# A change to a kernel

A Trainium2 kernel in Tile for eight cores. Each change is traced through the code before it is run; then its result is given, and at the end why.

## The inputs

From the reference program:

~~~python
D_MODEL = 1024
BATCH = 1
SEQ = 512
DEPTH = 2
P_DIM = 256
N_EVEN = (DEPTH + 1) // 2
N_ODD = DEPTH // 2
EPS = 1e-6
A_HEADS = 8
A_HEAD_DIM = 128
A_WIDTH = A_HEADS * A_HEAD_DIM
A_CHUNK = 64
B_HEADS = 16
B_HEAD_DIM = 64
B_WIDTH = B_HEADS * B_HEAD_DIM
B_RANK_W = 64
B_RANK_A = 64
B_LN_EPS = 64e-5
RW_SLAB = 3 * B_WIDTH + B_RANK_W + B_RANK_A
EV_WIDTH = A_WIDTH + B_WIDTH
EV_IN = 3 * A_WIDTH + RW_SLAB + EV_WIDTH
C_HEADS = 8
C_HEAD_DIM = 64
C_WIDTH = C_HEADS * C_HEAD_DIM
C_BLOCK = 256
C_TOPK = 3
C_QCHUNK = 16
D_BLOCKS = 8
D_BLOCK_DIM = 128
D_WIDTH = D_BLOCKS * D_BLOCK_DIM
D_CONV = 4
LRU_C = 8.0
OD_WIDTH = C_WIDTH + D_WIDTH
OD_IN = 3 * C_WIDTH + D_WIDTH + OD_WIDTH
kernel_name = 'hybrid_hgrn2_rwkv7_moba_rglru_trunk'
~~~

The reference program's inputs, by name, type and shape, before any split over the cores:

~~~text
x: bfloat16 [1, 512, 1024]
p: bfloat16 [2, 1, 512, 256]
ev_norm: bfloat16 [1, 1024]
ev_w_in: bfloat16 [1, 1024, 8320]
ev_w_out: bfloat16 [1, 2048, 1024]
hg_lb_logits: bfloat16 [1, 1024]
hg_norm: bfloat16 [1, 1024]
rw_mu: bfloat16 [1, 3200]
rw_w0: bfloat16 [1, 1024]
rw_w2: bfloat16 [1, 64, 1024]
rw_a0: bfloat16 [1, 1024]
rw_a2: bfloat16 [1, 64, 1024]
rw_k_k: bfloat16 [1, 1024]
rw_k_a: bfloat16 [1, 1024]
rw_r_k: bfloat16 [1, 1024]
rw_ln_g: bfloat16 [1, 1024]
rw_ln_b: bfloat16 [1, 1024]
od_norm: bfloat16 [1, 1024]
od_w_in: bfloat16 [1, 1024, 4096]
od_w_out: bfloat16 [1, 1536, 1024]
lru_conv_w: bfloat16 [1, 4, 1024]
lru_conv_b: bfloat16 [1, 1024]
lru_wa: bfloat16 [1, 8, 128, 128]
lru_ba: bfloat16 [1, 1024]
lru_wx: bfloat16 [1, 8, 128, 128]
lru_bx: bfloat16 [1, 1024]
lru_lambda: bfloat16 [1, 1024]
ple_proj: bfloat16 [2, 256, 1024]
ple_gate: bfloat16 [2, 1024, 1024]
ple_norm: bfloat16 [2, 1024]
final_norm: bfloat16 [1024]
~~~

## The kernel

This version passes the check below. Parts that the changes do not touch are left out, as marked.

~~~python
import math
import numpy as np
import ml_dtypes
import concourse.bass as bass
from concourse import mybir
F32 = mybir.dt.float32
BF = mybir.dt.bfloat16
A = mybir.AluOpType
AF = mybir.ActivationFunctionType
AX = mybir.AxisListType
ET = mybir.EngineType
CORES = ("core_a", "core_b", "hbm")
GROUPS = [list(range(8))]
DEC = math.exp(-0.5)
C0 = 0.5 * 64 * DEC
SET_LN = "natural_log_exp_and_others"
SET_TH = "exp_and_others"
def input_shard_spec():
    last = (None, CORES)
    return {
        "p": (None, None, CORES, None),
        "hg_norm": last,
        "rw_w0": last,
        "rw_w2": (None, None, CORES),
        "rw_a0": last,
        "rw_a2": (None, None, CORES),
        "rw_k_k": last,
        "rw_k_a": last,
        "rw_r_k": last,
        "rw_ln_g": last,
        "rw_ln_b": last,
        "lru_conv_w": (None, None, CORES),
        "lru_conv_b": last,
        "lru_wa": (None, CORES, None, None),
        "lru_ba": last,
        "lru_wx": (None, CORES, None, None),
        "lru_bx": last,
        "lru_lambda": last,
    }
def _consts():
    p = np.arange(128)[:, None]
    parts = {}
    j = np.arange(128)[None, :]
    parts["ident"] = (p == j) * 1.0
    parts["bd64"] = (p // 64 == j // 64) / 64.0
    parts["on128"] = np.ones((128, 128)) / 128.0
    parts["neg"] = np.where(j > p, 1e30, 0.0)
    t = np.arange(64)[None, :]
    q = p % 64
    parts["i64"] = (q == t) * 1.0
    parts["c64"] = (q == t) * 1.0 - 1.0 / 64
    parts["strict"] = (q < t) * 1.0
    parts["incl"] = (q <= t) * 1.0
    for l in range(6):
        h = 1 << l
        parts["lm%d" % l] = ((q // (2 * h) == t // (2 * h)) & ((q // h) % 2 == 0) & ((t // h) % 2 == 1)) * 1.0
    parts["hm0"] = (q == t) * 1.0
    for l in range(6):
        h = 1 << l
        parts["hm%d" % (l + 1)] = ((q // (2 * h) == t // (2 * h)) & ((q // h) % 2 == 0) & ((t // h) % 2 == 1)) * 1.0
    off, o = {}, 0
    for n, v in parts.items():
        off[n] = (o, v.shape[1])
        o += v.shape[1]
    arr = np.concatenate([np.asarray(v, np.float32) for v in parts.values()], 1).astype(ml_dtypes.bfloat16)
    return arr, off
def kernel(tc, ins, outs):
    nc = tc.nc
    V, S, G = nc.vector, nc.scalar, nc.gpsimd
    out = outs[0]
    carr, coff = _consts()
    pid = nc.partition_id()
    ctab = nc.inline_tensor(carr, name="ctab")
    pair_np = ((np.arange(128)[:, None] % 64) == (np.arange(128)[None, :] % 64)).astype(np.float32) / 1024.0
    pair_np = np.concatenate([pair_np, np.eye(128, dtype=np.float32)], 1)
    ptab = nc.inline_tensor(pair_np, name="ptab")
    phase = {"load": None, "tanh": [], "ln": []}
    NOSYNC = mybir.DependencyInfo(mybir.DependencyClass.NoSync, mybir.DependencyReason.DATA)
    SYNC = mybir.DependencyInfo(mybir.DependencyClass.Sync, mybir.DependencyReason.DATA)
    def table(name):
        i = S.preload_act_table_set(name)
        for o in phase["tanh"]:
            tc.add_manual_dep(i.ins, o.ins.name, NOSYNC, reason="table order")
        phase["tanh"] = []
        if phase["load"] is not None:
            tc.add_manual_dep(i.ins, phase["load"].ins.name, NOSYNC, reason="table order")
        phase["load"] = i
    def act(o, i, f, **kw):
        r = S.activation(o, i, f, **kw)
        if f in (AF.Tanh, AF.Ln, AF.Exp):
            tc.add_manual_dep(r.ins, phase["load"].ins.name, NOSYNC, reason="table order")
            phase["tanh"].append(r)
        return r
    def after(b, a):
        tc.add_manual_dep(b.ins, a.ins.name, NOSYNC, reason="order")
    def chain(*ops):
        ops = [o for o in ops if o is not None]
        for a, b in zip(ops, ops[1:]):
            after(b, a)
    class Ordered:
        on, last = False, None
        def matmul(self, *a, **kw):
            return self.add(nc.tensor.matmul(*a, **kw))
        def transpose(self, *a, **kw):
            return self.add(nc.tensor.transpose(*a, **kw))
        def add(self, i):
            if self.on and self.last is not None:
                after(i, self.last)
            self.last = i
            return i
    T = Ordered()
    import contextlib
    es = contextlib.ExitStack()
    with es:
        cp = es.enter_context(tc.sbuf_pool(name="const", bufs=1))
        pp = es.enter_context(tc.psum_pool(name="ps", bufs=1))
        PB = {"z": 2, "r": 4, "h": 2}
        def psum(name, dt=F32, n=512, tag="r"):
            return pp.tile([128, n], dt, name=name, tag=tag, bufs=PB[tag])
        CB = cp.tile([128, carr.shape[1]], BF, name="CB")
        pairi = cp.tile([128, 256], F32, name="pairi")
        pair, ident32 = pairi[:, 0:128], pairi[:, 128:256]
        vrowA = cp.tile([8, 128], BF, name="vrowA")
        vrow1 = cp.tile([7, 128], BF, name="vrow1")
        vrow2 = cp.tile([5, 128], BF, name="vrow2")
        vrowC = cp.tile([8, 128], BF, name="vrowC")
        vcolA = cp.tile([128, 8], F32, name="vcolA")
        vcolC = cp.tile([128, 8], F32, name="vcolC")
        vcol = cp.tile([128, 28], F32, name="vcol")
        aux = cp.tile([128, 16], F32, name="aux")
        rmask = cp.tile([128, 512], F32, name="rmask")
        w2a2 = cp.tile([128, 128], BF, name="w2a2")
        wax = cp.tile([128, 2, 128], BF, name="wax")
        wout = cp.tile([128, 16, 1024], BF, name="wout")
        pgate = [cp.tile([128, 8, 1024], BF, name="pgate0")]
        pproj = [cp.tile([128, 2, 1024], BF, name="pproj%d" % i) for i in range(2)]
        pin = cp.tile([64, 2, 256], BF, name="pin")
        xmy = cp.tile([128, 512], BF, name="xmy")
        gains = cp.tile([128, 4, 512], BF, name="gains")
        odw = cp.tile([128, 8, 512], BF, name="odw")
        bdrk = cp.tile([128, 128], BF, name="bdrk")
        pp5 = [cp.tile([128, 512], BF, name="pp5_%d" % i) for i in range(2)]
        def cst(n):
            o, w = coff[n]
            return CB[:, o:o + w]
        ident = cst("ident")
        i64 = cst("i64")
        l0 = contextlib.ExitStack()
        lp = l0.enter_context(tc.sbuf_pool(name="l0", bufs=1))
        def t_(name, dt=BF, n=512, tag=None, bufs=None):
            kw = {}
            if tag:
                kw = dict(tag=tag, bufs=bufs)
            return lp.tile([128, n], dt, name=name, **kw)
        xt = [lp.tile([128, 1024], BF, name="xt%d" % i, tag="xt", bufs=4) for i in range(4)]
        win = lp.tile([128, 9, 8, 128], BF, name="win")
        hT = lp.tile([128, 8, 512], BF, name="hT")
        x0 = ins["x"][0]
        SP = nc.sync
        wv = ins["ev_w_in"][0].rearrange("(k p) n -> p k n", p=128)
        off = {"q": 0, "f": 1024, "i": 2048, "r": 3072, "k": 4096, "v": 5120, "ga": 6272, "gb": 7296}
        order = ["lr", "k", "r", "v", "q", "gb", "ga", "f", "i"]
        slot = {n: i for i, n in enumerate(order)}
        rows1 = ["rw_w0", "rw_a0", "rw_k_k"]
        rows2 = ["hg_norm", "rw_k_a", "rw_r_k", "rw_ln_g", "rw_ln_b"]
        mu = ins["rw_mu"][0:1]
        def wload(n):
            if n == "lr":
                src = wv[:, :, 6144:6272]
            else:
                src = wv[:, :, bass.ds(pid * 128 + off[n], 128)]
            SP.dma_start(out=win[:, slot[n]], in_=src)
        def xload(i):
            SP.dma_start(out=xt[i][:], in_=x0[i * 128:(i + 1) * 128, :])
        def row(t, i, n):
            SP.dma_start(out=t[i:i + 1, :], in_=ins[n][0:1, :])
        xload(0)
        SP.dma_start(out=CB[:, 0:128], in_=ctab[:, 0:128])
        xload(1)
        SP.dma_start(out=vrowA[:], in_=ins["ev_norm"][0].rearrange("(k p) -> k p", p=128))
        xload(2)
        SP.dma_start(out=vrow1[0:3, :], in_=mu[0, 0:3072].rearrange("(s n) -> s n", s=3)[:, bass.ds(pid * 128, 128)])
        xload(3)
        wload("f")
        SP.dma_start(out=vrow1[3:4, :], in_=mu[:, 3072:3200])
        row(vrow1, 4, "rw_w0")
        row(vrow1, 5, "rw_a0")
        wload("lr")
        row(vrow1, 6, "rw_k_k")
        SP.dma_start(out=w2a2[0:64, :], in_=ins["rw_w2"][0])
        SP.dma_start(out=w2a2[64:128, :], in_=ins["rw_a2"][0])
        wload("k")
        row(vrow2, 0, "hg_norm")
        row(vrow2, 1, "rw_k_a")
        row(vrow2, 2, "rw_r_k")
        wload("r")
        row(vrow2, 3, "rw_ln_g")
        row(vrow2, 4, "rw_ln_b")
        wload("v")
        wload("q")
        SP.dma_start(out=CB[:, 128:], in_=ctab[:, 128:])
        for n in ["i", "gb", "ga"]:
            wload(n)
        for i, n in enumerate(["lru_conv_b", "lru_ba", "lru_bx", "lru_lambda"]):
            SP.dma_start(out=vrowC[i:i + 1, :], in_=ins[n][0:1, :])
        SP.dma_start(out=vrowC[4:8, :], in_=ins["lru_conv_w"][0])
        table(SET_LN)
        wrm = lp.tile([128, 512], BF, name="wrm", tag="th", bufs=2)
# ... lines 209 to 220 left out
        AT = lp.tile([128, 4, 128], BF, name="AT")
        G.memset(AT[:], 0.0)
        Ep = lp.tile([128, 8, 66], BF, name="Ep")
        G.memset(Ep[:, :, 1:2], math.exp(C0))
        def vload(rows, n, colt, name):
            ps_v = psum(name, BF, 1024, tag="r")
            T.transpose(ps_v[:, 0:n], rows[:], ident[0:n, 0:n])
            V.tensor_copy(colt[:, 0:n], ps_v[:, 0:n])
        sq = lp.tile([128, 1024], BF, name="sq", tag="D", bufs=3)
        ss = lp.tile([128, 4], F32, name="ss")
        lnx = lp.tile([128, 4], F32, name="lnx")
        rsx = lp.tile([128, 4], F32, name="rsx")
        ssb = lp.tile([128, 2], F32, name="ssb")
# ... lines 234 to 236 left out
        for i in range(4):
            sqv = lp.tile([128, 1024], BF, name="sqv", tag="D", bufs=3)
# ... lines 239 to 250 left out
            for _ in range(2):
                w = T.matmul(wz[:], lhsT=wrm[:, 0:128], rhs=wrm[:], start=True, stop=True)
                tc.add_manual_dep(w.ins, e.ins.name, SYNC, reason="keep warm")
# ... lines 254 to 264 left out
        vcol2 = cp.tile([128, 8], F32, name="vcol2")
# ... lines 266 to 268 left out
        dv = cp.tile([128, 16], F32, name="dv")
        V.tensor_scalar(dv[:, 0:4], vcol[:, 0:4], -1.0, 1.0, A.mult, A.add)
        V.tensor_scalar(dv[:, 4:6], vcol[:, 4:6], 0.5, None, A.mult)
        def zblock(n, tag="z"):
            ps = psum("z_" + n, tag=tag)
            for k in range(8):
                T.matmul(ps[:], lhsT=win[:, slot[n], k], rhs=hT[:, k], start=(k == 0), stop=(k == 7))
            return ps
        def zmix(n, mi, pool=False):
            ps = zblock(n)
            m = t_("mx_" + n)
            act(m[:], ps[:], AF.Identity, scale=dv[:, mi:mi + 1])
            if pool:
                m2 = t_("my", tag="th", bufs=2)
                act(m2[:, 0:511], ps[:, 0:511], AF.Identity, scale=vcol[:, mi:1 + mi])
                G.tensor_tensor(m[:, 1:], m[:, 1:], m2[:, 0:511], A.add)
            else:
                V.scalar_tensor_tensor(m[:, 1:], ps[:, 0:511], vcol[:, mi:1 + mi], m[:, 1:], A.mult, A.add)
            return m
        c8 = lambda ap: ap.rearrange("p (c t) -> p c t", t=64)
        hs = [slice(0, 64), slice(64, 128)]
        def cb(n):
            return cst(n).unsqueeze(1).to_broadcast([128, 8, 64])
        def ch(t):
            return lambda s, c: t[s, c * 64:c * 64 + 64]
        def ck(n):
            return lambda s, c: cst(n)[s, :]
        def mm16(ps, l, r):
            for c in range(8):
                for s in hs:
                    T.matmul(c8(ps[:])[s, c, :], lhsT=l(s, c), rhs=r(s, c), start=True, stop=True)
        def mmterms(dst, cs, terms):
            n = len(terms)
            for i, (l, r) in enumerate(terms):
                for ci, c in enumerate(cs):
                    for s in hs:
                        T.matmul(dst(s, c), lhsT=l(s, c), rhs=r(s, c), start=(i == 0 and ci == 0), stop=(i == n - 1), skip_group_check=True)
        zf = zblock("f", "h")
        nabs = t_("nabs", F32, tag="fa", bufs=2)
# ... lines 308 to 315 left out
        LR = zmix("lr", 3)
# ... lines 317 to 329 left out
        K = zmix("k", 1)
        R = zmix("r", 0, True)
        vload(vrow2, 5, vcol2, "ps_vB2")
        Em = t_("Em")
        Wc = lp.tile([128, 8], F32, name="Wc")
# ... lines 335 to 338 left out
        r = V.tensor_scalar(kk[:], K[:], col["rw_k_k"], None, A.mult)
        after(r, scanG)
        kk2 = t_("kk2")
        G.tensor_tensor(kk2[:], kk[:], kk[:], A.mult)
# ... lines 343 to 345 left out
        def q_fill(a, b):
            for k in range(a, b):
                T.matmul(zq[:], lhsT=win[:, slot["q"], k], rhs=hT[:, k], start=(k == 0), stop=(k == 7))
# ... lines 349 to 353 left out
        n2 = lp.tile([128, 8], F32, name="n2")
# ... lines 355 to 370 left out
        LT = t_("LT")
# ... lines 372 to 392 left out
        mI = lp.tile([128, 8, 64], BF, name="mI")
# ... lines 394 to 411 left out
        ov = ins["od_w_in"][0].rearrange("(k p) n -> p k n", p=128)
        for (o, n, src) in [(0, 64, pid * 64), (64, 64, pid * 64 + 2560), (128, 64, pid * 64 + 512), (192, 64, pid * 64 + 1024),
                            (256, 128, pid * 128 + 1536), (384, 128, pid * 128 + 3072)]:
            nc.sync.dma_start(out=odw[:, :, o:o + n], in_=ov[:, :, bass.ds(src, n)])
        nc.sync.dma_start(out=wax[:, 0], in_=ins["lru_wa"][0, 0])
        nc.sync.dma_start(out=wax[:, 1], in_=ins["lru_wx"][0, 0])
# ... lines 418 to 421 left out
        ngm = lp.tile([128, 1], F32, name="ngm")
        QK = {}
        def level(l):
# ... lines 425 to 431 left out
            else:
                D = lp.tile([128, 512], F32, name="D", bufs=3)
# ... lines 434 to 436 left out
                if l < 5:
                    after(d, btI)
                e1.tensor_tensor(v4(D)[:, :, 0, :], v4(Hh)[:, :, 0, :], ref, A.add)
                r = act(q[:], D[:], AF.Exp)
# ... lines 441 to 448 left out
        def psi_fill(n):
            for _ in range(n):
                i, k = psis.pop(0)
                T.matmul(psi[:, i * 128:(i + 1) * 128], lhsT=hT[:, k, i * 128:(i + 1) * 128], rhs=win[:, slot["i"], k], start=(k == 0), stop=(k == 7))
        Vi = t_("Vi")
        Vt, AK, RB, RK, Kt, Bn, bon = [t_(n) for n in ["Vt", "AK", "RB", "RK", "Kt", "Bn", "bon"]]
        AR = lp.tile([128, 8, 128], BF, name="AR")
        def prod(name, l, r):
            ps = psum(name, tag="z")
            mm16(ps, l, r)
            return ps
        def u_V():
            S.copy(Vt[:], prod("psV", ch(Vv), ck("c64"))[:])
        def u_At():
            S.copy(AR[:, :, 0:64], c8(prod("psAt", ch(at), ck("i64"))[:]))
        def u_AK():
            V.tensor_tensor(c8(AK[:]), c8(prod("psAK", ch(kt), ch(at))[:]), cb("strict"), A.mult)
        def u_Kt():
            S.copy(Kt[:], prod("psKt", ch(kt), ck("i64"))[:])
        def u_RB():
            ps = psum("psRB", tag="r")
            mm16(ps, ch(bt), ch(rt))
            S.copy(RB[:], ps[:])
            G.tensor_tensor(c8(RB[:]), c8(RB[:]), mI[:], A.mult)
        def u_Bt():
            V.tensor_tensor(c8(Bn[:]), c8(prod("psBt", ch(bt), ck("i64"))[:]), n2b, A.mult)
        def u_R2():
            S.copy(AR[:, :, 64:128], c8(prod("psR2", ch(AK), ch(Vt))[:]))
        def u_RK():
            ps = psum("psRK", tag="r")
            mm16(ps, ch(kt), ch(rt))
            S.copy(RK[:], ps[:])
            G.tensor_tensor(c8(RK[:]), c8(RK[:]), cb("incl"), A.mult)
        def u_bo():
            V.tensor_scalar(bdrk[:], cst("bd64"), col["rw_r_k"], 32.0, A.mult, A.mult)
            ps = psum("psbo", tag="r")
            T.matmul(ps[:], lhsT=bdrk[:], rhs=rkp[:], start=True, stop=True)
            S.copy(bon[:], ps[:])
            G.tensor_tensor(bon[:], bon[:], Vv[:], A.mult)
            G.tensor_scalar(bon[:], bon[:], dv[:, 9:10], None, A.add)
            G.tensor_tensor(bon[:], bon[:], sg["gb"][:], A.mult)
        pcs = {}
        def u_pc(lis):
            lev = [(kb, qs), (kb, q1)] + [(QK[l], QK[l]) for l in range(1, 6) if l in QK]
            for li in lis:
                if li % 2 == 0:
                    pcs[li // 2] = psum("pc%d" % (li // 2), tag="h")
                kl, ql = lev[li]
                for c in range(4):
                    for g in range(2):
                        b = slice(c * 128 + g * 64, c * 128 + g * 64 + 64)
                        T.matmul(pcv(li)[g * 64:g * 64 + 64, c, :], lhsT=kl[:, b], rhs=ql[:, b], start=True, stop=True, tile_position=(0, g * 64))
        def pcv(li):
            return pcs[li // 2][:].rearrange("p (l c t) -> p l c t", c=4, t=64)[:, li % 2]
# ... lines 503 to 505 left out
            def unit(k):
                def f():
                    if k == 0:
                        box[0] = psum("z_" + n, tag=tag)
                    zg = box[0]
                    T.matmul(zg[:], lhsT=win[:, slot[n], k], rhs=hT[:, k], start=(k == 0), stop=(k == 7))
                    if k == 7:
                        th = t_("th" + n, tag="th", bufs=2)
                        act(th[:], zg[:], AF.Tanh, scale=0.5)
                        sg[n] = t_("sg" + n)
                        V.scalar_tensor_tensor(sg[n][:], th[:], 1.0, zg[:], A.add, A.mult)
                return f
# ... lines 518 to 520 left out
        def gfill(n):
            for _ in range(n):
                gatemm.pop(0)()
        def fill():
            if fillers:
                fillers.pop(0)()
        HC = [range(0, 4), range(4, 8)]
        def hdst(ps):
            return lambda s, c: ps[s, (c % 4) * 64:(c % 4) * 64 + 64]
        def hmm(name, hf, terms):
            ps = psum(name, tag="r")
            mmterms(hdst(ps), HC[hf], terms)
            return ps
        def hsl(t, hf):
            return t[:, hf * 256:hf * 256 + 256]
        def evac(dst, ps, hf):
            return S.copy(hsl(dst, hf), ps[:, 0:256])
        def evac_id(dst, ps, hf):
            return V.tensor_tensor(c8(hsl(dst, hf)), c8(ps[:, 0:256]), i64.unsqueeze(1).to_broadcast([128, 4, 64]), A.add)
        psi_fill(32)
        X = t_("X0", tag="X", bufs=2)
        Y = t_("Y0", tag="Y", bufs=2)
# ... lines 543 to 545 left out
        for o in lateops:
            after(o, xI)
        V.tensor_tensor(c8(Y[:]), c8(LTl[0][:]), cb("i64"), A.add)
        act(Vi[:], psi[:], AF.Copy, scale=0.5)
        gate = None
        for l in range(1, 6):
            P = t_("P%d" % l, tag="P", bufs=2)
# ... lines 553 to 570 left out
            if l == 4:
                for ll in (5, 6, 7):
                    r = level(ll)
                    tc.add_manual_dep(r.ins, gate.ins.name, NOSYNC, reason="order")
            for ll in {1: (1, 2, 8), 2: (3, 4)}.get(l, ()):
                level(ll)
            X, Y = Xn, Yn
# ... lines 578 to 580 left out
        Z = lp.tile([128, 8, 128], BF, name="Z")
# ... lines 582 to 598 left out
        St = lp.tile([128, 8, 64], BF, name="St")
        def st_scale(c):
            return V.tensor_scalar(St[:, c + 1], c8(psN[:])[:, c], Wc[:, c:c + 1], None, A.mult)
        def st_mm(c):
            for s in hs:
                T.matmul(c8(psN[:])[s, c], lhsT=ch(Mc)(s, c), rhs=St[s, c], start=False, stop=True, skip_group_check=True)
        def st_y(c):
            for s in hs:
                T.matmul(c8(psYo[:])[s, c], lhsT=St[s, c], rhs=ch(Rq)(s, c), start=False, stop=True, skip_group_check=True)
        st0 = st_scale(0)
        am = lp.tile([128, 7, 4, 64], BF, name="am")
        o6 = coff["hm0"][0]
        def mask(pi):
            n = 1 if pi == 3 else 2
            raw = t_("raw", tag="P", bufs=2)
            S.copy(raw[:, 0:256 * n], pcs[pi][:, 0:256 * n])
            m = CB[:, o6 + 128 * pi:o6 + 128 * pi + 64 * n].rearrange("p (l t) -> p l t", t=64).unsqueeze(2).to_broadcast([128, n, 4, 64])
            V.tensor_tensor(am[:, 2 * pi:2 * pi + n], raw[:, 0:256 * n].rearrange("p (l c t) -> p l c t", l=n, t=64), m, A.mult)
# ... lines 617 to 667 left out
        p9 = psum("p9", tag="h")
        for c in range(2):
            T.matmul(p9[:, c * 256:(c + 1) * 256], lhsT=QK[8][:, c * 128:(c + 1) * 128], rhs=QK[8][:, 256:512], start=True, stop=True)
        A9 = t_("A9")
        S.copy(A9[:], p9[:])
        st_y(6)
        st_y(7)
        po = psum("po", tag="h")
        vi = lambda c: Vi[:, c * 128:(c + 1) * 128]
        mmo = [(po[:, c * 128:(c + 1) * 128], vi(c), AT[:, c]) for c in range(4)]
        mmo += [(po[:, 128:256], vi(0), A8[:, 0:128]), (po[:, 384:512], vi(2), A8[:, 128:256])]
        mmo += [(po[:, 256:512], vi(c), A9[:, c * 256:(c + 1) * 256]) for c in range(2)]
        for i, (o_, l_, r_) in enumerate(mmo):
            T.matmul(o_, lhsT=l_, rhs=r_, start=(i == 0), stop=(i == len(mmo) - 1), skip_group_check=True)
        def headnorm(pso, mat, eps, name):
            s2 = t_("s2" + name, tag="P", bufs=2)
            act(s2[:], pso[:], AF.Square)
            ps = psum("psn" + name, tag=("h" if name == "a" else "r"))
            T.matmul(ps[:], lhsT=mat, rhs=s2[:], start=True, stop=True)
            r = t_("rs" + name, tag="X", bufs=2)
            act(lnr[name][:], ps[:], AF.Ln, bias=eps)
            act(r[:], lnr[name][:], AF.Exp, scale=-0.5)
            y = t_("yn" + name)
            V.tensor_tensor(y[:], pso[:], sgn[name][:], A.mult)
            V.tensor_tensor(y[:], y[:], r[:], A.mult)
            return y
        lnr = {n: t_("lnr" + n, F32, tag="fa", bufs=2) for n in "ba"}
        sgn = {n: t_("sgn" + n) for n in "ba"}
        V.tensor_scalar(sgn["a"][:], sg["ga"][:], dv[:, 10:11], None, A.mult)
        V.tensor_scalar(sgn["b"][:], sg["gb"][:], dv[:, 8:9], None, A.mult)
        rcvA = cp.tile([128, 8, 64], BF, name="rcvA")
        rcvB = cp.tile([128, 8, 64], BF, name="rcvB")
        def a2a(rcv, y):
            with tc.collective(replica_groups=GROUPS, shared_outs=[rcv[:]], sems=1) as cc:
                (recv,) = cc.sems
                inc = cc.remote_dma_broadcast_einops(rcv[:], y, remote_sem=recv, rearrange="R p S f -> S p R f")
                cc.wait_inc(recv, 16, acquire=[rcv[:]])
        table(SET_LN)
        ya = headnorm(po, cst("on128"), aux[:, 3:4], "a")
        a2a(rcvA, ya[:].rearrange("p (s f) -> p s f", s=8))
        yb = headnorm(psYo, cst("bd64"), aux[:, 2:3], "b")
        ybI = V.tensor_tensor(yb[:], yb[:], bon[:], A.add)
        a2a(rcvB, yb[:].rearrange("p (s f) -> p s f", s=8))
        def warm(n, dep=None):
            ps = psum("warm2")
            for _ in range(n):
                w = T.matmul(ps[:], lhsT=ident, rhs=wout[:, 0, 0:512], start=True, stop=True)
                if dep is not None:
                    tc.add_manual_dep(w.ins, dep.ins.name, SYNC, reason="keep warm")
        ps1 = [psum("psx1a", tag="z"), psum("psx1b", tag="h")]
        ws = [slice(0, 256), slice(256, 512)]
        for c in range(2):
            T.matmul(ps1[c][:, 0:256], lhsT=ident, rhs=xmy[:, ws[c]], start=True, stop=False, skip_group_check=True)
        vload(vrowC, 8, vcolC, "ps_vC")
        def proj(i):
            pT = cp.tile([128, 2, 64], BF, name="pT%d" % i)
            pst = psum("pst", BF, 1024, tag="r")
            for k in range(2):
                T.transpose(pst[:, k * 64:k * 64 + 64], pin[:, i, k * 128:(k + 1) * 128], ident[0:64, 0:64])
            V.tensor_copy(pT[:].rearrange("p k t -> p (k t)"), pst[:, 0:128])
            ps = psum("pspp", tag="r")
            for h in range(2):
                for k in range(2):
                    T.matmul(ps[64 * h:64 * h + 64, :], lhsT=pT[:, k], rhs=pproj[i][:, k, 512 * h:512 * h + 512], start=(k == 0), stop=(k == 1), tile_position=(0, 64 * h))
            after(V.tensor_scalar(pp5[i][:], ps[:], 0.5, None, A.mult), ybI)
        proj(0)
        warm(3)
        V.tensor_scalar(dv[:, 12:14], vcolC[:, 1:3], 0.5, None, A.mult)
        sp = cp.tile([128, 3], F32, name="sp")
        ea = cp.tile([128, 1], F32, name="ea")
        act(ea[:], col["lam"], AF.Abs)
        act(ea[:], ea[:], AF.Exp, scale=-1.0)
        act(ea[:], ea[:], AF.Ln, bias=aux[:, 4:5])
        V.tensor_scalar(sp[:, 1:2], col["lam"], -1.0, 0.0, A.mult, A.max)
        V.tensor_scalar(sp[:, 0:1], ea[:], sp[:, 1:2], 4.0, A.add, A.mult)
        V.tensor_scalar(sp[:, 2:3], sp[:, 0:1], -1.0, None, A.mult)
        dcw = cp.tile([128, 4, 128], BF, name="dcw")
        for j in range(4):
            G.tensor_scalar(dcw[:, j], ident, col["cw%d" % j], None, A.mult)
        def half(ps, c, rcv, ow, rows, last, ranks=range(8)):
            w0 = None
            for r in ranks:
                for h in range(2):
                    o = 512 * h + 256 * c
                    w = T.matmul(ps[c][64 * h:64 * h + 64, 0:256], lhsT=rcv[rows, r], rhs=ow[rows, r, o:o + 256],
                                 start=False, stop=(last and r == 7), tile_position=(rows.start, 64 * h), skip_group_check=True)
                    w0 = w0 or w
            return w0
        ALL = slice(0, 128)
        for c in range(2):
            half(ps1, c, rcvA, wout[:, 0:8], ALL, False)
        gate_w = half(ps1, 0, rcvB, wout[:, 8:16], ALL, True)
        half(ps1, 1, rcvB, wout[:, 8:16], ALL, True, range(5))
        l0.close()
        lp = es.enter_context(tc.sbuf_pool(name="l1", bufs=1, reuse_waits="tile"))
        def t2(name, dt=BF, n=512, tag=None):
            if tag:
                return lp.tile([128, n], dt, name=name, tag=tag, bufs=1)
            return lp.tile([128, n], dt, name=name)
        owD = lp.tile([128, 8, 1024], BF, name="owD")
        owC = lp.tile([128, 8, 1024], BF, name="owC")
        pgate.append(lp.tile([128, 8, 1024], BF, name="pgate1"))
        def late(o, i, g):
            d = nc.sync.dma_start(out=o, in_=i)
            tc.add_manual_dep(d.ins, g.ins.name, SYNC, reason="late weights")
        late(owD[:], ins["od_w_out"][0][512:1536].rearrange("(k p) n -> p k n", p=128), gate_w)
        def gated(x, i, name, rest):
            xg = t2("xg" + name, tag="xg")
            s1 = lp.tile([128, 2], F32, name="s1" + name)
            sq = t2("sq" + name, tag="sq")
            r1 = lp.tile([128, 1], F32, name="r1" + name)
            r2 = lp.tile([128, 2], F32, name="r2" + name)
            xT = [lp.tile([128, 2, 2, 64], BF, name="xT%s%d" % (name, c)) for c in range(2)]
            xq = t2("xq" + name, F32)
            th = t2("th" + name)
            def stage(c):
                xI = V.scalar_tensor_tensor(xg[:, ws[c]], x[c][:, 0:256], 0.5, gains[:, 2 * i, ws[c]], A.mult, A.mult)
                after(act(sq[:, ws[c]], x[c][:, 0:256], AF.Square, accum_out=s1[:, c:c + 1]), xI)
                pt = psum("pt%s%d" % (name, c), BF, 1024)
                for j in range(2):
                    T.transpose(pt[:, j * 128:(j + 1) * 128], xg[:, (2 * c + j) * 128:(2 * c + j + 1) * 128], ident)
                return pt
            def evac(c, pt):
                return V.tensor_copy(xT[c][:].rearrange("p j h t -> p (j h t)"), pt[:, 0:256])
            pg = [psum("pg%s%d" % (name, c)) for c in range(2)]
            def unit(c, jj):
                for hh in range(2):
                    for j in range(2):
                        for h in range(2):
                            o = 512 * h + 256 * c
                            T.matmul(pg[c][64 * h:64 * h + 64, 0:256], lhsT=xT[jj][:, j, hh], rhs=pgate[i][:, hh * 4 + 2 * jj + j, o:o + 256],
                                     start=(jj == 0 and hh == 0 and j == 0), stop=(jj == 1 and hh == 1 and j == 1), tile_position=(0, 64 * h))
            pt = stage(0)
            rest()
            evac(0, pt)
            unit(0, 0)
            pt = stage(1)
            eI = evac(1, pt)
            pr = psum("pr" + name)
            T.matmul(pr[:, 0:2], lhsT=pair, rhs=s1[:], start=True, stop=True)
            V.scalar_tensor_tensor(r2[:], pr[:, 0:2], 1.0, aux[:, 8:10], A.mult, A.add, accum_out=r1[:])
            G.tensor_tensor(r1[:], r1[:], aux[:, 7:8], A.pow)
            unit(1, 0)
            unit(0, 1)
            unit(1, 1)
            for c in range(2):
                after(V.tensor_tensor(xq[:, ws[c]], x[c][:, 0:256], pp5[i][:, ws[c]], A.add), eI)
            for c in range(2):
                act(th[:, ws[c]], pg[c][:, 0:256], AF.Tanh, scale=r1[:])
            table(SET_LN)
            return xq, th
        def finish(xq, th, i, name):
            s1 = lp.tile([128, 2], F32, name="s1" + name)
            tm = t2("tm" + name)
            sq = t2("sq" + name, tag="sq")
            order = [[], []]
            for c in range(2):
                order[c].append(V.tensor_tensor(tm[:, ws[c]], th[:, ws[c]], pp5[i][:, ws[c]], A.mult))
                order[c].append(V.tensor_tensor(xq[:, ws[c]], xq[:, ws[c]], tm[:, ws[c]], A.add))
                prev = V.scalar_tensor_tensor(sq[:, ws[c]], xq[:, ws[c]], 1.0, xq[:, ws[c]], A.mult, A.mult, accum_out=s1[:, c:c + 1])
                order[c].append(prev)
            (ta, xa, sa), (tb, xb, sb) = order
            chain(ta, xa, tb, sa, xb, sb)
            return s1, prev
        table(SET_TH)
        x2, th2 = gated(ps1, 0, "p0", lambda: half(ps1, 1, rcvB, wout[:, 8:16], ALL, True, range(5, 8)))
        xg = t2("xgh", tag="xg")
        ppg = t2("ppg")
        V.tensor_tensor(ppg[:], pp5[0][:], gains[:, 1], A.mult)
        xqg = t2("xqg")
        V.tensor_tensor(xqg[:], x2[:], gains[:, 1], A.mult)
        s1, sqI = finish(x2, th2, 0, "h2")
        for c, e in enumerate([G, V]):
            o = e.tensor_tensor(xg[:, ws[c]], th2[:, ws[c]], ppg[:, ws[c]], A.mult)
            if c:
                after(o, sqI)
            e.tensor_tensor(xg[:, ws[c]], xg[:, ws[c]], xqg[:, ws[c]], A.add)
        psb = psum("psb")
        for c in range(2):
            T.matmul(psb[:, 0:64], lhsT=s1[:, c:c + 1].to_broadcast([128, 128]), rhs=pair[:, 0:64], start=(c == 0), stop=(c == 1))
        pt = psum("ptTh2", BF, 1024)
        for j in range(4):
            T.transpose(pt[:, j * 128:(j + 1) * 128], xg[:, j * 128:(j + 1) * 128], ident)
        warm(4)
        rb = lp.tile([128, 64], F32, name="rb")
        act(rb[:], psb[:, 0:64], AF.Ln, bias=aux[:, 3:4])
        act(rb[:], rb[:], AF.Exp, scale=-0.5)
        rbb = rb[:].unsqueeze(1).to_broadcast([128, 4, 64])
        ptv = pt[:, 0:512].rearrange("p (j h t) -> p h j t", h=2, t=64)
        h2 = [lp.tile([128, 4, 64], BF, name="h2_%d" % h) for h in range(2)]
        hA = [lp.tile([128, 8, 4, 64], BF, name="hA%d" % h) for h in range(2)]
        for h in range(2):
            hI = V.tensor_tensor(h2[h][:], ptv[:, h], rbb, A.mult)
        table(SET_TH)
        with tc.collective(replica_groups=GROUPS, shared_outs=[hA[0][:], hA[1][:]], sems=2) as cc:
            for h in range(2):
                cc.remote_dma_broadcast_einops(hA[h][:].rearrange("p r j t -> p r (j t)"), h2[h][:].rearrange("p j t -> p (j t)"), remote_sem=cc.sems[h], repeat="R p f -> S p R f")
            for h in range(2):
                cc.wait_inc(cc.sems[h], 16, acquire=[hA[h][:]])
        proj(1)
        pz = {}
        zo = {"d": (256, "z"), "gd": (384, "z"), "qg": (0, "h"), "kv": (128, "h")}
        def zodd(n, hh):
            o, tag = zo[n]
            if hh == 0:
                pz[n] = psum("zo" + n, tag=tag)
            for j in range(4):
                m = T.matmul(pz[n][:].rearrange("p (r t) -> p r t", t=64), lhsT=odw[:, hh * 4 + j, o:o + 128], rhs=hA[hh][:, :, j, :],
                             start=(hh == 0 and j == 0), stop=(hh == 1 and j == 3), skip_group_check=True)
            return m
        zodd("d", 0)
        zodd("gd", 0)
        gate_z = zodd("d", 1)
        late(pgate[1][:], ins["ple_gate"][1].rearrange("(k p) n -> p k n", p=128), gate_z)
        late(owC[64:128], ins["od_w_out"][0][0:512].rearrange("(k p) n -> p k n", p=64), gate_z)
        xp = lp.tile([128, 516], BF, name="xp")
        V.memset(xp[:, 0:4], 0.0)
        S.copy(xp[:, 4:516], pz["d"][:])
        zodd("gd", 1)
        psx = psum("psxc")
        for j in range(4):
            T.matmul(psx[:], lhsT=dcw[:, j], rhs=xp[:, 1 + j:513 + j], start=(j == 0), stop=(j == 3))
        xc = t2("xc")
        act(xc[:], psx[:], AF.Identity, bias=col["conv_b"])
        zodd("qg", 0)
        psr = psum("psr")
        psg = psum("psg")
        T.matmul(psr[:], lhsT=wax[:, 0], rhs=xc[:], start=True, stop=True)
        T.matmul(psg[:], lhsT=wax[:, 1], rhs=xc[:], start=True, stop=True)
        thr = t2("thr", F32)
        thi = t2("thi", F32)
        thd = t2("thd")
        gd = t2("gd")
        thdI = act(thd[:], pz["gd"][:], AF.Tanh, scale=0.5)
        thrI = act(thr[:], psr[:], AF.Tanh, scale=0.5, bias=dv[:, 12:13])
        av = t2("av", F32)
        tt = t2("tt", F32)
        ttI = act(tt[:], thr[:], AF.Tanh, scale=sp[:, 0:1], bias=sp[:, 0:1])
        avI = act(av[:], thr[:], AF.Exp, scale=sp[:, 2:3], bias=sp[:, 2:3])
        thiI = act(thi[:], psg[:], AF.Tanh, scale=0.5, bias=dv[:, 13:14])
        zodd("qg", 1)
        zodd("kv", 0)
        zodd("kv", 1)
        zqg, zkv = pz["qg"], pz["kv"]
        gdI = V.scalar_tensor_tensor(gd[:], thd[:], 1.0, pz["gd"][:], A.add, A.mult)
        qT = lp.tile([64, 512], BF, name="qT")
        qI = V.tensor_scalar(qT[:], zqg[0:64, :], -0.125, None, A.mult)
        a2 = t2("a2", F32)
        aI = V.tensor_tensor(a2[:], av[:], av[:], A.mult)
        a2I = V.scalar_tensor_tensor(a2[:], a2[:], 1.0, tt[:], A.add, A.mult)
        kT = lp.tile([64, 512], BF, name="kT")
        kI = V.tensor_copy(kT[:], zkv[0:64, :])
        gc = lp.tile([128, 512], BF, name="gc")
        thc = lp.tile([128, 512], BF, name="thc")
        thcI = act(thc[64:128, :], zqg[64:128, :], AF.Tanh, scale=0.5)
        gcI = V.scalar_tensor_tensor(gc[64:128, :], thc[64:128, :], 1.0, zqg[64:128, :], A.add, A.mult)
        table(SET_LN)
        lnI = act(a2[:], a2[:], AF.Ln, bias=aux[:, 6:7])
        exI = act(a2[:], a2[:], AF.Exp, scale=0.5)
        ix = t2("ix", F32)
        G.tensor_scalar(ix[:], thi[:], 1.0, None, A.add)
        G.tensor_tensor(ix[:], ix[:], xc[:], A.mult)
        ps3 = [psum("ps3a", tag="z"), psum("ps3b", tag="z")]
        mx = lp.tile([128, 4], F32, name="mx")
        rsum = lp.tile([128, 4], F32, name="rsum")
        Pm = lp.tile([128, 4, 512], BF, name="Pm")
        vt = lp.tile([128, 4, 64], BF, name="vt")
        vfm = lp.tile([128, 512], BF, name="vfm")
        mI_, pI, rI, nI = [], [], [], []
        for i in (3, 2, 1, 0):
            w = (i + 1) * 128
            pss = psum("pss")
            if i:
                T.matmul(pss[:, 0:i * 128], lhsT=qT[:, i * 128:w], rhs=kT[:, 0:i * 128], start=True, stop=True)
            T.matmul(pss[:, i * 128:w], lhsT=qT[:, i * 128:w], rhs=kT[:, i * 128:w], start=True, stop=False)
            T.matmul(pss[:, i * 128:w], lhsT=ident, rhs=cst("neg"), start=False, stop=True)
            mI_.append(V.tensor_reduce(mx[:, i:i + 1], pss[:, 0:w], AX.X, A.min))
            pI.append(act(Pm[:, i, 0:w], pss[:, 0:w], AF.Exp, bias=mx[:, i:i + 1], scale=-1.0, accum_out=rsum[:, i:i + 1]))
            rI.append(V.reciprocal(rsum[:, i:i + 1], rsum[:, i:i + 1]))
            nI.append(V.tensor_scalar(Pm[:, i, 0:w], Pm[:, i, 0:w], rsum[:, i:i + 1], 0.5, A.mult, A.mult))
        bb = t2("bb", F32)
        bbI = G.tensor_tensor(bb[:], ix[:], a2[:], A.mult)
        hd = t2("hd", F32)
        hdI = V.tensor_tensor_scan(hd[:], av[:], bb[:], 0.0, A.mult, A.add)
        yd = t2("yd")
        ydI = V.scalar_tensor_tensor(yd[:], hd[:], 0.25, gd[:], A.mult, A.mult)
        for c in range(2):
            T.matmul(ps3[c][:, 0:256], lhsT=ident32, rhs=x2[:, ws[c]], start=True, stop=False, skip_group_check=True)
        warm(5)
        vI = S.copy(vfm[64:128, :], zkv[64:128, :])
        psv = psum("psv")
        for c in range(4):
            T.matmul(psv[:, c * 64:c * 64 + 64], lhsT=vfm[64:128, c * 128:(c + 1) * 128], rhs=i64[64:128, :], start=True, stop=True)
        warm(2)
        vtI = S.copy(vt[:].rearrange("p i d -> p (i d)"), psv[:, 0:256])
        chain(thrI, ttI, avI, thiI, thcI, lnI, exI, *pI, vI, vtI)
        chain(gdI, qI, aI, a2I, kI, gcI, *mI_, rI[0], nI[0], hdI, rI[1], rI[2], rI[3], nI[1], nI[2], nI[3], ydI)
        rcvD = lp.tile([128, 8, 64], BF, name="rcvD")
        rcvC = lp.tile([128, 8, 64], BF, name="rcvC")
        a2a(rcvD, yd[:].rearrange("p (s f) -> p s f", s=8))
        pso = psum("pso", tag="h")
        PT = []
        for j in range(4):
            ptp = psum("ptp", BF, 1024)
            for i in range(j, 4):
                T.transpose(ptp[:, i * 128:(i + 1) * 128], Pm[:, i, j * 128:(j + 1) * 128], ident)
            PT.append(lp.tile([128, 512], BF, name="PT%d" % j))
            if j % 2:
                ptI = S.copy(PT[j][:, j * 128:], ptp[:, j * 128:512])
            else:
                V.tensor_copy(PT[j][:, j * 128:], ptp[:, j * 128:512])
        table(SET_TH)
        after(phase["load"], ptI)
        for j in range(4):
            T.matmul(pso[64:128, j * 128:512], lhsT=vt[:, j], rhs=PT[j][:, j * 128:], start=(j == 0), stop=(j == 3), tile_position=(0, 64))
        for c in range(2):
            half(ps3, c, rcvD, owD, ALL, False)
        yc = lp.tile([128, 512], BF, name="yc")
        V.tensor_tensor(yc[64:128, :], pso[64:128, :], gc[64:128, :], A.mult)
        with tc.collective(replica_groups=GROUPS, shared_outs=[rcvC[64:128]], sems=1) as cc:
            cc.remote_dma_broadcast_einops(rcvC[64:128], yc[64:128, :].rearrange("p (s f) -> p s f", s=8), remote_sem=cc.sems[0], rearrange="R p S f -> S p R f")
            cc.wait_inc(cc.sems[0], 16, acquire=[rcvC[64:128]])
        CR = slice(64, 128)
        half(ps3, 0, rcvC, owC, CR, True)
        half(ps3, 1, rcvC, owC, CR, True, range(5))
        def rest():
            half(ps3, 1, rcvC, owC, CR, True, range(5, 8))
            warm(1)
        x4, th4 = gated(ps3, 1, "p1", rest)
        yg = t2("yg", F32)
        s1, sqI = finish(x4, th4, 1, "fin")
        pr = psum("prfin")
        for c in range(2):
            T.matmul(pr[:, 0:1], lhsT=pair, rhs=s1[:, c:c + 1], start=(c == 0), stop=(c == 1))
        r1 = lp.tile([128, 1], F32, name="r1fin")
        act(r1[:], pr[:, 0:1], AF.Ln, bias=aux[:, 3:4])
        act(r1[:], r1[:], AF.Exp, scale=-0.5)
        after(V.tensor_tensor(yg[:], x4[:], gains[:, 3], A.mult), sqI)
        yf = [lp.tile([128, 256], BF, name="yf%d" % c) for c in range(2)]
        oall = [lp.tile([128, 8, 256], BF, name="oall%d" % c) for c in range(2)]
        for c in range(2):
            V.tensor_scalar(yf[c][:], yg[:, 256 * c:256 * c + 256], r1[:], None, A.mult)
        with tc.collective(replica_groups=GROUPS, shared_outs=[oall[0][:], oall[1][:]], sems=2) as cc:
            for c in range(2):
                cc.remote_dma_broadcast_einops(oall[c][:], yf[c][:], remote_sem=cc.sems[c], repeat="R p f -> S p R f")
            for c in range(2):
                cc.wait_inc(cc.sems[c], 16, acquire=[oall[c][:]])
        for c in range(2):
            for h in range(2):
                o = 512 * h + 256 * c
                nc.sync.dma_start(out=out[0][:, o:o + 256].rearrange("(r t) f -> t r f", t=64), in_=oall[c][64 * h:64 * h + 64])
~~~

## The check

Each version is built for the chip and then run in the instruction-level simulator with its race detector on. The run must end, and the outputs must be finite and agree with the reference within bounds. A version can fail by a data race, a semaphore race, a deadlock, NaN or inf, wrong values, a read of memory that it has not written, or a refusal by the build. The simulator fills memory that was never written with NaN and refuses most reads of bytes that still belong to an earlier tile. Tile gives a tile its slot at its first write; tiles of one tag take their slots in the order in which the code first writes them, while other ready work may be reordered; a deadlock over slots is found when the kernel is built. The race detector takes semaphore waits and drains, with what follows from them, as order. Queue order serves between TensorE's matmuls and transposes, except in the row-tile case below; on another engine it does not order a compute instruction's write after an earlier compute instruction's read, whatever the distance. It also counts as data races, when nothing orders them, two engines on one PSUM bank and 32-partition quadrant, reads included; two matmuls from different row tiles of one tiling mode into one bank and quadrant; and two Pool instructions in which different Q7 cores both read or both write the same 16 partitions, the cores being counted from each operand's start partition. A wait on an engine's compute instruction covers its earlier compute instructions. Most reads of SBUF or PSUM bytes last written under another tensor's name are refused, padding included.

## Change 1, to the kernel above

~~~diff
--- before.py
+++ after.py
@@ -3,6 +3,8 @@
 import ml_dtypes
 import concourse.bass as bass
 from concourse import mybir
+from concourse.kernels.custom_comms.operand import DstId, remote_transfer
+from concourse.libnrt import PhysicalAddress, get_dma_mask_from_physical, logical_to_physical_core_id
 F32 = mybir.dt.float32
 BF = mybir.dt.bfloat16
 A = mybir.AluOpType
@@ -1008,10 +1010,16 @@
         for c in range(2):
             V.tensor_scalar(yf[c][:], yg[:, 256 * c:256 * c + 256], r1[:], None, A.mult)
         with tc.collective(replica_groups=GROUPS, shared_outs=[oall[0][:], oall[1][:]], sems=2) as cc:
-            for c in range(2):
-                cc.remote_dma_broadcast_einops(oall[c][:], yf[c][:], remote_sem=cc.sems[c], repeat="R p f -> S p R f")
-            for c in range(2):
-                cc.wait_inc(cc.sems[c], 16, acquire=[oall[c][:]])
+            for arm in tc.SwitchCoreId([ET.Pool], n=512):
+                me = arm.logical % 8
+                cores = [logical_to_physical_core_id(arm.logical - me + r, arm.node_id_4 & 1, trn_type="TRN2") for r in range(8)]
+                masks = [get_dma_mask_from_physical(c, cores[0]) for c in cores]
+                to = DstId(rid=arm.pa.rid, pnc=PhysicalAddress.from_phys(cores[0]).pnc)
+                for c in range(2):
+                    cc.remote_dma_fused([remote_transfer(dst_ids=[to], dma_engine_mask=masks[me], remote_sem=cc.sems[c].sem, src=yf[c][:], dst=oall[c][:, me])])
+                if me == 0:
+                    for c in range(2):
+                        cc.wait_inc(cc.sems[c], sum(m.bit_count() for m in masks), acquire=[oall[c][:]])
         for c in range(2):
             for h in range(2):
                 o = 512 * h + 256 * c
~~~

### Trace

1. The diff has two hunks.
 - Imports: `DstId`, `remote_transfer`, `PhysicalAddress`, `get_dma_mask_from_physical` and `logical_to_physical_core_id` are added. No memory is touched.
 - Final collective: two `remote_dma_broadcast_einops` calls become, inside `tc.SwitchCoreId([ET.Pool], n=512)`, two `remote_dma_fused` calls. They read `yf[c]` and write `oall[c][:, me]` on one destination `to`, with semaphore `cc.sems[c].sem`. `wait_inc` moves under `if me == 0:` and its count becomes a sum of mask bits. No pool tag, PSUM bank or tile shape changes.

2. Shapes. `yf[c]` is `[128, 256]` BF. `oall[c]` is `[128, 8, 256]` BF, 4096 bytes a partition, and `oall[c][:, me]` is `[128, 256]`, 512 bytes a partition. Source and destination both hold 128 x 256 elements. For `me = 0` the slice covers bytes 0 to 511, for `me = 3` bytes 1536 to 2047, for `me = 7` bytes 3584 to 4095. Eight senders fill the 4096 bytes once and do not overlap, so there is no write-write conflict among the arriving rows. Both ends are SBUF, which a DMA can reach, and neither side casts.

3. Which core receives? In an arm, `cores[r]` is the physical id of `arm.logical - me + r`, so `cores[0]` is the first core of the group of eight. `to` is built from `cores[0]` in every arm. With `arm.logical = 0`, `me = 0` and the core sends to itself. With 3, `me = 3` and the base is again 0. With 7, the base is 0. So all eight cores send to core 0 and to no other. The removed call had `repeat="R p f -> S p R f"`, which gave every core S all eight rows R.

4. Which semaphore value does core 0 wait for? The old wait was 16 for each `c`. The new one is `sum(m.bit_count() for m in masks)`, where sender r uses `masks[r]`, the mask for the route from `cores[r]` to `cores[0]`. Each sender evaluates the same list, so `masks[me]` in its arm is the r-th mask in core 0's sum. If each engine in the mask posts one increment, the sum is exactly the arriving total. What `get_dma_mask_from_physical` returns is not printed, and the Trainium skill does not say how remote increments split over a mask. The DMA page does state that the participating engines' last descriptors each post a strongly ordered +1, landing after that engine's data. The sum fits that arithmetic. The two halves use separate semaphores, `cc.sems[0]` and `cc.sems[1]`, so one half cannot fill the other's count. No semaphore race is visible.

5. Is there a hang? Cores 1 to 7 have no `wait_inc` in their arms, and nothing increments their two semaphores. Core 0 waits for eight senders, itself included, and every arm issues its two sends before any wait for those rows. Nothing in the printed lines blocks a sender on core 0's wait. No cycle is found.

6. Is `yf[c]` ready when sent? The lines `V.tensor_scalar(yf[c][:], yg[:, 256 * c:256 * c + 256], r1[:], None, A.mult)` precede the switch, and the source is named as `src=yf[c][:]`. Generated dependencies order that read, and nothing writes `yf` afterwards. This access is closed by the declared source.

7. Is the destination free on core 0 when a remote row lands? `shared_outs=[oall[0][:], oall[1][:]]` still names both tiles in the collective context, as before, so its readiness declaration remains. `oall` is a fresh tile of the `l1` pool, written nowhere before.

8. Who reads `oall`? After the switch, unconditionally and outside any `me` test, stand `nc.sync.dma_start(out=out[0][:, o:o + 256]..., in_=oall[c][64 * h:64 * h + 64])`. They run on every core, four DMAs: c = 0, h = 0 reads partitions 0 to 63 of `oall[0]`; c = 0, h = 1 reads 64 to 127; the last, c = 1, h = 1, reads 64 to 127 of `oall[1]`. On each core they read all 8 rows, 4096 bytes a partition per tile.

9. On core 0 the question is whether those bytes have arrived. `cc.wait_inc(..., acquire=[oall[c][:]])` under `me == 0` covers all eight rows of both halves, and the output DMAs depend on the acquired tile. Core 0 comes out complete.

10. On core 3 the question is who wrote `oall[0]`. The only printed writes of `oall` are the fused transfers, and by step 3 each lands on `cores[0]`. Core 3's own row also goes to core 0; there is no local copy. No `memset` of `oall` exists. So core 3 reads 8 rows that nobody wrote under that name, and the same holds for cores 1, 2 and 4 to 7. The removed waits were those cores' only acquire, and the broadcast was their only writer.

11. What do those bytes hold? `lp` of layer 1 is opened after `l0.close()` with `reuse_waits="tile"`, so it takes space that `l0` tiles such as `win` and `hT` gave back. Each `oall` range either still belongs to an earlier tile, which the check refuses, or was never written, so it holds NaN. The exact addresses cannot be formed from the printed lines, but both branches are a read of memory that this version has not written. A dependency on the declared shared output orders an access; it supplies no data.

12. Could only core 0's output matter? `input_shard_spec` gives no placement for `out`, and each core still writes the whole of `out[0]`. If only core 0's tensor were compared, its values would be right. The invalid reads on the other seven cores would still be executed, on every schedule, by the same four DMAs. That leaves some room for a pass if those cores' reads are not examined.

13. Weighing. Steps 2 and 4 to 7 show no fault on core 0's path. Step 10 gives a certain fault on seven cores, met at the first output DMA, before any comparison of values. The forecast is a read of unwritten or stale `oall` bytes on cores other than 0. The main uncertainty is whether those cores' final reads count.

Verdict before the run: it reads memory that it has not written, or goes out of bounds (chance of passing: 25 in 100).

### Result

The version read memory that it had not written, or went out of bounds.

~~~text
concourse.bass_interp.WorkerFailure: Worker process crashed during simulation: 2 (exit code 1), 8 (exit code 1)
Worker 2 raised RuntimeError: Attempt to read data for sbuf tensor oall0_1956 (id: 229) accessed memory that's potentially conflicting with
- am_1135 (line 611, id: 134)
- Rq_1136 (line 156, id: 135)
- sgga_1183 (line 156, id: 138)
[len(self.mem_ids) 
~~~

## Trying a fix

Steps 10 and 11 found this fault: worker 2's read of `oall0_1956` meets bytes of the layer-0 tiles `am_1135`, `Rq_1136` and `sgga_1183`. Workers 2 and 8 crashed. Rows go to `cores[0]` only, so the output DMAs must run there only; `pid` can guard them.

~~~diff
--- before.py
+++ after.py
@@ -1021,6 +1021,7 @@
                     for c in range(2):
                         cc.wait_inc(cc.sems[c], sum(m.bit_count() for m in masks), acquire=[oall[c][:]])
-        for c in range(2):
-            for h in range(2):
-                o = 512 * h + 256 * c
-                nc.sync.dma_start(out=out[0][:, o:o + 256].rearrange("(r t) f -> t r f", t=64), in_=oall[c][64 * h:64 * h + 64])
+        with tc.If(pid < 1):
+            for c in range(2):
+                for h in range(2):
+                    o = 512 * h + 256 * c
+                    nc.sync.dma_start(out=out[0][:, o:o + 256].rearrange("(r t) f -> t r f", t=64), in_=oall[c][64 * h:64 * h + 64])
~~~

Seven cores no longer read `oall`, and core 0 still waits for its announced counts before its four output DMAs. The new risks are the conditional block, whose branch must agree with `me == 0`, and `out` left unwritten on seven cores, which fails if every copy is compared. A wrong mask sum could also have been hidden behind the first failure. The second risk weighs most. Chance of passing: 50 in 100.

The patched version passed the check.

The pass confirms that guarding the output DMAs cures the refused read. It also shows that the check did not need `out` from the other seven cores; the patched version was not run on a chip. "must run there only" is too strong: a writer of `oall` on every core, such as sends to all eight, would also end that read. The patch gives up `out` on seven cores.

## Why change 1 failed

The rule comes from the check: most reads of bytes that still belong to an earlier tile are refused, this one among them, so each core that reads `oall` needs a writer of it there. Before the change, `repeat="R p f -> S p R f"` filled `oall` on every core. No wait could help: on the seven cores it would bring no data.

On a chip the seven cores would send stale layer 0 bytes to `out`. Whether anything uses those outputs is not shown, so the harm there is unclear and not run.

The trace in hindsight. Steps 3 and 10 decided it: one destination, eight readers.

Step 5 is false where it says "nothing increments their two semaphores": the join pads the other arms up to the largest announced total, so a dependent after the join has a count to meet. Its "before any wait" also treats `wait_inc` as executed, though it only declares a count. Its conclusion of no hang stands. Step 10 shares the slip where it says the removed waits "were those cores' only acquire": in the failing version the reads after the join wait on those cores too, for the padded count, which brings no rows.

Step 11 gave `win` and `hT` only as examples of layer 0 tiles; the message, which is cut off, names three others, and settles the earlier-tile branch against the NaN branch for `oall0` on worker 2. Step 12's doubt is settled on both sides: such reads are examined, while the patched version passed with no output DMA on seven cores. Step 4 rested on unprinted mask values; the patched version keeps that count and ran.

To carry over. When a broadcast to all cores is narrowed to one receiver, check every unconditional read of the destination on the other cores: each needs a writer of those bytes under that name, or must be guarded or dropped, since a declared wait brings no data.
